# A change to a kernel

A Trainium2 kernel in raw Bass. Each change is traced through the code before it is run; then its result is given, and at the end why.

## The inputs

From the reference program:

~~~python
D_MODEL = 1024
BATCH = 1
SEQ = 256
DEPTH = 2
CONV_WIDTH = D_MODEL // 2
CONV_GROUPS = 8
CONV_KERNEL = 31
N_HEADS = 8
HEAD_DIM = 64
N_KV_HEADS = 2
GQA = N_HEADS // N_KV_HEADS
ATTN_WIDTH = N_HEADS * HEAD_DIM
KV_WIDTH = N_KV_HEADS * HEAD_DIM
MIX_WIDTH = CONV_WIDTH + ATTN_WIDTH
N_BRANCH = 3
IN_WIDTH = 2 * CONV_WIDTH + ATTN_WIDTH + 6 * KV_WIDTH + N_HEADS * N_BRANCH
CMP_BLOCK = 32
CMP_STRIDE = 16
CMP_HIDDEN = 256
SEL_BLOCK = 64
SEL_TOPK = 8
WINDOW = 512
Q_BLOCK = 128
FORCE_BONUS = 1e4
NEG_INF = -1e30
D_FF = 2816
N_EXPERTS = 8
TOP_K = 2
D_FF_EXPERT = 3584
N_DENSE = (DEPTH + 1) // 2
N_MOE = DEPTH // 2
EPS = 1e-6
kernel_name = "hymba_conformer_nsa_moe_block"
_drawn_inputs = setup_inputs
def setup_inputs(seed: int = 0) -> dict:
    key = jax.random.key(seed)
    ks = jax.random.split(key, 32)
    def nrm(k, shape, scale):
        return jax.random.normal(k, shape, jnp.float32) * scale
    L, Dh = DEPTH, HEAD_DIM
    return {
        "x": nrm(ks[0], (BATCH, SEQ, D_MODEL), 1.0),
        "attn_norm_g": 1.0 + nrm(ks[1], (L, D_MODEL), 0.02),
        "w_in": nrm(ks[2], (L, D_MODEL, IN_WIDTH), D_MODEL ** -0.5),
        "conv_dw_w": nrm(ks[3], (L, CONV_KERNEL, CONV_WIDTH), CONV_KERNEL ** -0.5),
        "conv_dw_b": nrm(ks[4], (L, CONV_WIDTH), 0.02),
        "conv_ln_g": 1.0 + nrm(ks[5], (L, CONV_WIDTH), 0.02),
        "conv_ln_b": nrm(ks[6], (L, CONV_WIDTH), 0.02),
        "q_norm_g": 1.0 + nrm(ks[7], (L, Dh), 0.02),
        "k_norm_g": 1.0 + nrm(ks[8], (L, N_BRANCH, Dh), 0.02),
        "cmp_pos_k": nrm(ks[9], (L, CMP_BLOCK, Dh), 0.1),
        "cmp_pos_v": nrm(ks[10], (L, CMP_BLOCK, Dh), 0.1),
        "cmp_k_w1": nrm(ks[11], (L, CMP_BLOCK * Dh, CMP_HIDDEN), (CMP_BLOCK * Dh) ** -0.5),
        "cmp_k_b1": nrm(ks[12], (L, CMP_HIDDEN), 0.02),
        "cmp_k_w2": nrm(ks[13], (L, CMP_HIDDEN, Dh), CMP_HIDDEN ** -0.5),
        "cmp_k_b2": nrm(ks[14], (L, Dh), 0.02),
        "cmp_v_w1": nrm(ks[15], (L, CMP_BLOCK * Dh, CMP_HIDDEN), (CMP_BLOCK * Dh) ** -0.5),
        "cmp_v_b1": nrm(ks[16], (L, CMP_HIDDEN), 0.02),
        "cmp_v_w2": nrm(ks[17], (L, CMP_HIDDEN, Dh), CMP_HIDDEN ** -0.5),
        "cmp_v_b2": nrm(ks[18], (L, Dh), 0.02),
        "w_out": nrm(ks[19], (L, MIX_WIDTH, D_MODEL), MIX_WIDTH ** -0.5),
        "ffn_norm_g": 1.0 + nrm(ks[20], (L, D_MODEL), 0.02),
        "dense_w1": nrm(ks[21], (N_DENSE, D_MODEL, D_FF), D_MODEL ** -0.5),
        "dense_w3": nrm(ks[22], (N_DENSE, D_MODEL, D_FF), D_MODEL ** -0.5),
        "dense_w2": nrm(ks[23], (N_DENSE, D_FF, D_MODEL), D_FF ** -0.5),
        "router_w": nrm(ks[24], (N_MOE, D_MODEL, N_EXPERTS), D_MODEL ** -0.5),
        "moe_w1": nrm(ks[25], (N_MOE, N_EXPERTS, D_MODEL, D_FF_EXPERT), D_MODEL ** -0.5),
        "moe_w3": nrm(ks[26], (N_MOE, N_EXPERTS, D_MODEL, D_FF_EXPERT), D_MODEL ** -0.5),
        "moe_w2": nrm(ks[27], (N_MOE, N_EXPERTS, D_FF_EXPERT, D_MODEL), D_FF_EXPERT ** -0.5),
    }
def setup_inputs(seed=0):
    import zlib
    import numpy as np
    out = dict(_drawn_inputs(seed))
    spreads = {}
    factors = {'q_norm_g': 2.689,
     'k_norm_g': 4.149,
     'cmp_pos_k': 3.113,
     'cmp_k_b1': 8.0,
     'cmp_k_b2': 6.557,
     'cmp_v_b1': 2.822,
     'cmp_v_b2': 3.737}
    for name, (base, spread) in spreads.items():
        noise = np.random.default_rng([zlib.crc32(name.encode()), seed]).standard_normal(out[name].shape)
        drawn = base * np.exp(spread * noise) if base else spread * noise
        out[name] = __import__('jax').numpy.asarray(drawn.astype(out[name].dtype))
    for name, factor in factors.items():
        out[name] = (out[name] * factor).astype(out[name].dtype)
    return out
~~~

## The kernel

This version passes the check below. Parts that the changes do not touch are left out, as marked.

~~~python
from contextlib import ExitStack
import concourse.bass as bass
from concourse import mybir
P = 128
BANK = 512
ALU = mybir.AluOpType
ACT = mybir.ActivationFunctionType
F32 = mybir.dt.float32
F32R = mybir.dt.float32r
I32 = mybir.dt.int32
AX_X = mybir.AxisListType.X
NEG = -1e30
EPS = 1e-6
def hymba_trunk(nc, x, w_in, cmp_k_w1, cmp_v_w1, w_out, dense_w1, dense_w3, dense_w2,
                moe_w1, moe_w3, moe_w2, small, rows, router, out):
    S, D = x.shape
# ... lines 17 to 21 left out
    CMP_BLOCK, CMP_STRIDE = 32, 16
    NCMP = (S - CMP_BLOCK) // CMP_STRIDE + 1
# ... lines 24 to 27 left out
    E, FE = moe_w1.shape[0], moe_w1.shape[2]
    NT = S // P
    KD = D // P
# ... lines 31 to 39 left out
    FCH = FE // BANK
    FB = BANK // P
    PAIR = 2
# ... lines 43 to 48 left out
        at += n
    NSM = at
    assert small.shape[2] == NSM
    SLOTS, SLOT, PIECE, RAW, SPLIT = 4, 8 * BANK, 4 * BANK, 7, 3
    DG = 2 * P
    NDG = FD // DG
    assert FD % DG == 0
    stream = []
    for l in range(L):
        stream += [("win", l, 0), ("win", l, 1), ("win", l, 3), ("win", l, 4), ("win", l, 2)]
        stream += [("cmp", l, 0), ("cmp", l, 1), ("wout", l, 0), ("wout", l, 1)]
        if l == 0:
            stream += [("d1", 0, 0), ("d3", 0, 0)]
            for g in range(1, NDG):
                stream += [("d1", 0, g), ("d3", 0, g), ("d2", 0, g - 1)]
            stream += [("d2", 0, NDG - 1)]
    slots = [key for key in stream if key[0][0] != "d"]
    pieces = [key for key in stream if key[0][0] == "d"]
    slot_of = {key: n for n, key in enumerate(slots)}
    halved = [key for key in slots if key[0] == "win" and key[2] < 2]
    turn_of = {key: len([o for o in slots[:n + 1] if o not in halved and slot_of[o] % SLOTS == n % SLOTS])
               for n, key in enumerate(slots)}
    piece_of = {key: n for n, key in enumerate(pieces)}
    BASE = len(pieces)
    expert_stream = [("e1", 0, 0), ("e1", 0, 1), ("e3", 0, 0), ("e3", 0, 1)]
    for c in range(1, FCH):
        expert_stream += [("e1", c, 0), ("e1", c, 1), ("e3", c, 0), ("e3", c, 1), ("e2", c - 1, 0), ("e2", c - 1, 1)]
    expert_stream += [("e2", FCH - 1, 0), ("e2", FCH - 1, 1)]
    XS = len(expert_stream)
    xplace = {key: m for m, key in enumerate(expert_stream)}
# ... lines 79 to 87 stand in the diff
        at = [0]
        for kind in KIND:
            at.append(at[-1] + (big if kind is BIG_UNIT else small))
        return at, big
    PIECES, SPLITS, LANDED = tally(XS, 2 * XS), tally(XS, 0), tally(16 * XS // RAW, 32 * XS // RAW)
    CHUNKS, BIG_CHUNKS, SMALL_CHUNKS = tally(FCH, FCH), tally(FCH, 0), tally(0, FCH)
    ONE, TWO, FOUR, XS_ADDS = tally(1, 1), tally(2, 2), tally(4, 4), tally(0, 2)
    SEL_AT = [0]
    for pair in range(TURNS):
        SEL_AT.append(SEL_AT[-1] + sum(NT * (1 if KIND[PAIR * pair + h] is BIG_UNIT else 2) for h in range(PAIR)))
    ctx = ExitStack()
    with ctx:
        def sb(name, shape, dt=F32):
            return ctx.enter_context(nc.sbuf_tensor(name, shape, dt))
        def sem(name):
            return ctx.enter_context(nc.semaphore(name))
        ring = sb("ring", [P, SLOTS * SLOT])
        SHIFT = 16
        assert SHIFT * 4 == 64
        scratch_phase = ExitStack()
        scratch = scratch_phase.enter_context(nc.sbuf_tensor("scratch", [P, 2 * SPLIT * PIECE + 2 * SHIFT], F32))
        scratch_phase.close()
        w_split = sb("w_split", [P, 2 * SPLIT * PIECE + 2 * SHIFT], F32R)
        x_sb = sb("x_sb", [P, NT, D])
        hn = sb("hn", [P, NT, D])
        hT = sb("hT", [P, KD, S])
        par = sb("par", [P, L, NSM])
        rows_sb = sb("rows_sb", [33, rows.shape[1]])
        router_sb = sb("router_sb", [P, KD, E])
        ident = sb("ident", [P, P])
        before = sb("before", [P, P])
# ... lines 119 to 139 left out
        rank_at = sb("rank_at", [P, E])
        half_ms = rv[:, 6:8, :]
        pos_tab = sb("pos_tab", [P, NT, PASSES * E + PAIR])
# ... lines 143 to 215 left out
        xe_hi = sb_e("xe_hi", [P, KD, PAIR * CAP], F32R)
        xe_lo = sb_e("xe_lo", [P, KD, PAIR * CAP], F32R)
        actT_hi, actT_lo = sb_e("actT_hi", [P, 2, BANK], F32R), sb_e("actT_lo", [P, 2, BANK], F32R)
        ye_hi, ye_lo = sb_e("ye_hi", [P, D], F32R), sb_e("ye_lo", [P, D], F32R)
        sel = sb_e("sel", [P, NT, PAIR * CAP], F32R)
# ... lines 221 to 274 left out
        hback_psum, h_hi_ready, h_split = sem("hback_psum"), sem("h_hi_ready"), sem("h_split")
        sg_ready, act_ready = sem("sg_ready"), sem("act_ready")
        actT_psum, actT_hi_ready, actT_ready = sem("actT_psum"), sem("actT_hi_ready"), sem("actT_ready")
        xs_ready, small_actT_ready, order_ready = sem("xs_ready"), sem("small_actT_ready"), sem("order_ready")
        sel_ready, selT_psum, selT_ready = sem("sel_ready"), sem("selT_psum"), sem("selT_ready")
        xe_psum, xe_ready = sem("xe_psum"), sem("xe_ready")
# ... lines 281 to 320 left out
        def nth(j, counts, n):
            at, each = counts
            if j is None:
                return n
            if isinstance(j, int):
                return at[j] + n
            pair, h = j
            return pair * (PAIR * each) + (at[UNITS] + h * each + n)
        def nth_pair(pair, n):
            if isinstance(pair, int):
                return pair * (2 * QB) + n
            return pair * (2 * QB) + (TURNS * (2 * QB) + n)
        def selected(pair):
            if isinstance(pair, int):
                return SEL_AT[pair + 1]
            return pair * (NT * PAIR) + (SEL_AT[TURNS] + NT * PAIR)
        def wait_raw(eng, t, j=None):
            eng.wait_ge(piece_arrived[t % RAW], nth(j, LANDED, 16 * (t // RAW + 1)))
        def freed(u, m):
            n = PIECES[0][u] + m - RAW
            v = max(o for o in range(UNITS) if PIECES[0][o] <= n)
            if KIND[v] is BIG_UNIT:
                return w_lo_ready, nth(v, SPLITS, BASE + n - PIECES[0][v] + 1)
# ... lines 344 to 366 left out
        QB = KD // 2
        XE_PART = ((0, 0), (0, 1), (1, 0), (1, 1), (0, 2), (0, 3), (1, 2), (1, 3))
        XE_BANK = (1, 3, 7, 0, 2, 1, 3, 7)
        XE_AFTER = {5: 1, 6: 2, 7: 3}
        HBACK_BANK, POS_BANK, COUNT0 = (3, 4, 6, 5), 1, 32
        PASS = E // PAIR
        block = ctx.enter_context(nc.Block())
        @block.sync
        def _(sp):
# ... lines 376 to 413 left out
            def stream_big(u):
                w = weights(0 if u == 0 else expert_at(COLUMN[u]))
# ... lines 416 to 422 left out
            def stream_small(u):
                w = [weights(expert_at(COLUMN[u] + a)) for a in range(2)]
# ... lines 425 to 430 left out
            for unit in range(1, UNITS):
                if KIND[unit] is BIG_UNIT:
                    stream_big(unit)
                else:
                    stream_small(unit)
            sp.wait_ge(trips_ready, 1)
            more = sp.value_load(trips_i[0:1, 0:1], min_val=0, max_val=PASS)
            with sp.If(more > 0):
                sp.wait_ge(w_used, BASE + PIECES[0][UNITS])
                with sp.Fori(0, E) as j:
                    w = weights(j)
                    for m, (kind, c, half) in enumerate(expert_stream):
                        sp.wait_ge(w_lo_ready, j * XS + (BASE + SPLITS[0][UNITS] + m - RAW + 1))
                        fetch(w, m, kind, c, half)
            for q in range(NT * NH):
                n, i = divmod(q, NT)
                sp.wait_ge(token_added, q + 1)
                sp.dma_start(out[i * P:(i + 1) * P, n * BANK:(n + 1) * BANK],
                             x_sb[:, i, n * BANK:(n + 1) * BANK]).then_inc(stored, 16)
            sp.wait_ge(stored, 16 * NT * NH)
        @block.gpsimd
        def _(pl):
            nc.gpsimd.memset(ident[:], 0.0).then_inc(const_step, 1)
            nc.gpsimd.memset(ones[:], 1.0).then_inc(const_step, 1)
            nc.gpsimd.memset(causal[:], 0.0).then_inc(const_step, 1)
            nc.gpsimd.memset(cmask[:], 1.0).then_inc(const_step, 1)
            nc.gpsimd.memset(cneg[:], 0.0).then_inc(const_step, 1)
            nc.gpsimd.memset(group_mean[:], 1.0 / HD).then_inc(const_step, 1)
            nc.gpsimd.memset(minus_half[:], -0.5).then_inc(const_step, 1)
            nc.gpsimd.memset(before[:], 1.0).then_inc(const_step, 1)
            nc.gpsimd.iota(iota_f[:], pattern=[[1, P]], base=0, channel_multiplier=0,
# ... lines 462 to 468 stand in the diff
            pl.wait_ge(const_step, 12)
            nc.gpsimd.memset(tie[:, 0:1], float(16 * S * E)).then_inc(tie_ready, 1)
            nc.gpsimd.affine_select(out=ident[:], in_=ident[:], compare_op=ALU.not_equal, fill=1.0, base=0,
                                    pattern=[[-1, P]], channel_multiplier=1).then_inc(const_ready, 1)
            nc.gpsimd.affine_select(out=causal[:, P:], in_=causal[:, P:], compare_op=ALU.is_ge, fill=NEG, base=0,
                                    pattern=[[-1, P]], channel_multiplier=1).then_inc(const_ready, 1)
            for m, fill in ((cmask, 0.0), (cneg, NEG)):
                nc.gpsimd.affine_select(out=m[:], in_=m[:], compare_op=ALU.is_ge, fill=fill,
                                        base=-(CMP_BLOCK - 1), pattern=[[P, NT], [-CMP_STRIDE, NCMP]],
                                        channel_multiplier=1).then_inc(const_ready, 1)
            nc.gpsimd.affine_select(out=before[:], in_=before[:], compare_op=ALU.is_ge, fill=0.0, base=-1,
                                    pattern=[[1, P]], channel_multiplier=-1).then_inc(const_ready, 1)
            for n, p0 in enumerate((0, HD)):
                pl.wait_ge(const_ready, 5 + n)
                blk = group_mean[p0:p0 + HD, HD - p0:2 * HD - p0]
                nc.gpsimd.memset(blk, 0.0).then_inc(const_ready, 1)
            pl.wait_ge(const_ready, 7)
            nc.gpsimd.memset(u[:, :, 0:PAD], 0.0).then_inc(pads_ready, 1)
            nc.gpsimd.memset(cp[:], 0.0).then_inc(pads_ready, 1)
            nc.gpsimd.memset(kcT[:], 0.0).then_inc(pads_ready, 1)
            for l in range(L):
                def norm(m):
                    for i in range(NT):
                        pl.wait_ge(ms_ready, NT * m + i + 1)
                        nc.gpsimd.tensor_tensor(rms[:, i:i + 1], ss[:, i:i + 1], minus_half[:, 0:1],
                                                ALU.pow).then_inc(rms_ready, 1)
                def squares(h):
                    pl.wait_ge(centred_ready, 2 * l + h + 1)
                    part = slice(2 * h, 2 * h + 2)
                    nc.gpsimd.tensor_tensor(u[:, part, PAD:], y[:, part, :], y[:, part, :],
# ... lines 499 to 540 left out
        def _(sc):
# ... lines 542 to 558 left out
            def high_part(t, j=None):
                wait_raw(sc, t, j)
                if t >= SPLIT:
                    if isinstance(j, int) and t < BASE + SPLIT and j > 0 and KIND[j - 1] is SMALL_UNIT:
                        sc.wait_ge(w_used, nth(j - 1, PIECES, t - SPLIT + 1))
                    else:
                        sc.wait_ge(w_used, nth(j, PIECES, t - SPLIT + 1))
# ... lines 566 to 775 left out
            def gathered(pair, q):
                sc.wait_ge(xe_psum, nth_pair(pair, q + 1))
                low, k = XE_PART[q]
                nc.scalar.copy((xe_hi, xe_lo)[low][:, 2 * k:2 * k + 2, :],
                               bank[XE_BANK[q]][:].rearrange("p (k s) -> p k s", k=2)).then_inc(xe_ready, 1)
            def scaled_high(j):
                sc.wait_ge(w_used, nth(j, PIECES, BASE))
                sc.wait_ge(selT_ready, nth(j, TWO, 0))
# ... lines 784 to 786 left out
            def own_slots(j):
                sc.wait_ge(selT_psum, nth(j, ONE, 1))
                nc.scalar.copy(selT[:], bank[7][:, 0:S]).then_inc(selT_ready, 1)
                nc.scalar.copy(slot_weight[:], bank[7][:, S:S + 1]).then_inc(selT_ready, 1)
            def silu(j, c):
                if c >= 2:
                    sc.wait_ge(act_ready, nth(j, CHUNKS, c - 1))
                nc.scalar.activation(sg[:, c % 2, :], bank[c % 2][:], ACT.Silu).then_inc(sg_ready, 1)
            def big_expert(j, following, first=False):
                def actT_high(c):
                    sc.wait_ge(actT_psum, nth(j, CHUNKS, c + 1))
                    nc.scalar.copy(actT_hi[:, c % 2, :], bank[4][:]).then_inc(actT_hi_ready, 1)
                done = SPLIT if first else 0
                for c in range(FCH):
                    e1_end = xplace["e1", c, 1]
                    while done <= min(e1_end + SPLIT, XS - 1):
                        high_part(BASE + done, j)
                        done += 1
                        if done == xplace["e3", 0, 0] + 1:
                            scaled_high(j)
                    if c >= 1:
                        actT_high(c - 1)
                    sc.wait_ge(w_used, nth(j, PIECES, BASE + e1_end + 1))
                    silu(j, c)
                    if c == 3:
                        own_slots(j)
                while done < xplace["e2", FCH - 1, 0]:
                    high_part(BASE + done, j)
                    done += 1
                if following is not None:
                    for q in range(3):
                        gathered(following, q)
# ... lines 819 to 825 stand in the diff
                scaled_high(u)
                for c in range(FCH):
                    sc.wait_ge(w_used, nth(u, PIECES, BASE + 2 * xplace["e1", c, 1] + 2))
                    silu(u, c)
                    if c >= 1:
# ... lines 831 to 847 stand in the diff
                for q in range(3):
                    gathered(TURNS, q)
                with sc.Fori(0, PASS) as pair:
                    nc.scalar.activation(cstat[:, 1:2], ones[:, 0:1], ACT.Silu)
                    for q in range(3, 2 * QB):
                        gathered(pair, q)
                    big_expert((pair, 0), None)
                    big_expert((pair, 1), pair + 1)
                for q in range(3, 2 * QB):
                    gathered(TURNS + PASS, q)
            scaled_high((more, 0))
        @block.vector
        def _(dv):
            steps = [0]
            def link(ins):
                steps[0] += 1
                ins.then_inc(dve_step, 1)
                dv.wait_ge(dve_step, steps[0])
            V = nc.vector
            def p_(l, name, i=0, n=1):
                return par[:, l, col[name] + i:col[name] + i + n]
            dv.wait_ge(const_ready, 7)
            dv.wait_ge(pads_ready, 3)
            def mean_square(m, i):
                dv.wait_ge(ss_ready, NH * (NT * m + i + 1))
                V.tensor_scalar(ss[:, i:i + 1], half_ms[:, i, 0:1], half_ms[:, i, 1:2], EPS, ALU.add,
                                ALU.add).then_inc(ms_ready, 1)
            def scaled_rows(m, i):
                dv.wait_ge(rms_ready, NT * m + i + 1)
                V.tensor_scalar(hn[:, i, :], x_sb[:, i, :], rms[:, i:i + 1], None, ALU.mult).then_inc(hn_ready, 1)
# ... lines 878 to 895 left out
            def gained(m, i, h=None):
                l, ffn = divmod(m, 2)
                gain = p_(l, "ffn_g" if ffn else "attn_g", 0, KD)
                for h in range(2) if h is None else (h,):
# ... lines 900 to 908 left out
            def low_part(t, j=None):
                dv.wait_ge(w_hi_ready, nth(j, SPLITS, t + 1))
# ... lines 911 to 1245 left out
            link(V.tensor_tensor(perm[:], rank[:].unsqueeze(1).to_broadcast([P, E, E]),
                                 rank_at[:].unsqueeze(2).to_broadcast([P, E, E]), ALU.is_equal))
# ... lines 1248 to 1252 left out
            def chosen_slots(column, slots):
                for i in range(NT):
                    V.tensor_scalar(sel[:, i, slots], iota_f[:, 0:slots.stop - slots.start],
                                    pos_tab[:, i, bass.ds(column, 1)], None, ALU.is_equal).then_inc(sel_ready, 1)
            def select(pair):
                for h in range(PAIR):
                    if not isinstance(pair, int):
                        chosen_slots(pair * PAIR + (E + h), slice(h * CAP, (h + 1) * CAP))
                    elif KIND[PAIR * pair + h] is BIG_UNIT:
                        chosen_slots(COLUMN[PAIR * pair + h], slice(h * CAP, (h + 1) * CAP))
                    else:
                        for a in range(2):
                            chosen_slots(COLUMN[PAIR * pair + h] + a, half_slots(2 * h + a))
            select(0)
# ... lines 1267 to 1294 left out
            def scaled_low(j):
                dv.wait_ge(selT_ready, nth(j, TWO, 0))
                for n in range(NH):
                    dv.wait_ge(ye_hi_ready, nth(j, TWO, n + 1))
# ... lines 1299 to 1302 left out
            def add_back(j, done=added):
                for q, b in enumerate(BACK):
                    n, i = divmod(q, NT)
                    dv.wait_ge(back_psum, nth(j, FOUR, q + 1))
                    add_to_x(b, i, n).then_inc(done, 1)
            def gated(j, c, e3_used):
                dv.wait_ge(sg_ready, nth(j, CHUNKS, c + 1))
                dv.wait_ge(w_used, e3_used)
                V.tensor_tensor(act[:, c % 2, :], sg[:, c % 2, :], bank[2 + c % 2][:], ALU.mult).then_inc(act_ready, 1)
            def big_expert(j, following, first=False):
                def actT_low(c):
                    dv.wait_ge(actT_hi_ready, nth(j, BIG_CHUNKS, c + 1))
                    V.tensor_tensor(actT_lo[:, c % 2, :], bank[4][:], actT_hi[:, c % 2, :].bitcast(F32),
                                    ALU.subtract).then_inc(actT_ready, 1)
                done = SPLIT if first else 0
                for c in range(FCH):
                    e1_end = xplace["e1", c, 1]
                    while done <= min(e1_end + SPLIT, XS - 1):
                        low_part(BASE + done, j)
                        done += 1
                        if done == xplace["e3", 0, 0] + 1:
                            scaled_low(j)
                    if c >= 1:
                        actT_low(c - 1)
                    if done < XS:
                        low_part(BASE + done, j)
                        done += 1
                    gated(j, c, nth(j, PIECES, BASE + xplace["e3", c, 1] + 1))
                    if c == 0 and not first:
                        add_back(j)
                    if c == 1 and isinstance(j, int) and j % PAIR == 0 and KIND[j + 1] is SMALL_UNIT:
                        whole_tokens(j + 1)
                    if c == 3 and following is not None:
                        dv.wait_ge(selT_psum, nth(j, ONE, 1))
                        select(following)
                while done <= xplace["e2", FCH - 1, 0]:
                    low_part(BASE + done, j)
                    done += 1
                actT_low(FCH - 1)
                low_part(BASE + xplace["e2", FCH - 1, 1], j)
            def whole_tokens(u):
                for half in range(2):
                    dv.wait_ge(xe_ready, nth_pair(u // PAIR, (half + 1) * QB))
# ... lines 1346 to 1352 stand in the diff
                for c in range(FCH):
# ... lines 1354 to 1364 stand in the diff
                for h in range(PAIR):
                    chosen_slots(E + h, slice(h * CAP, (h + 1) * CAP))
                with dv.Fori(0, PASS) as pair:
                    big_expert((pair, 0), None)
                    big_expert((pair, 1), pair + 1)
            scaled_low((more, 0))
            add_back((more, 0), token_added)
        @block.tensor
        def _(pe):
            T = nc.tensor
            pe.wait_ge(const_ready, 7)
            def keep_busy(b, n):
                for _ in range(n):
                    T.transpose(bank[b][:, 0:P], ident[:], ident[:])
            def transpose_rows(m, i, h=None):
                pe.wait_ge(hn_ready, NT * m + i + 1)
                for h in range(2) if h is None else (h,):
                    for k in range(4):
                        last = T.transpose(bank[TR_BANK[m % 2][2 * i + h]][:, k * P:(k + 1) * P],
                                           hn[:, i, (4 * h + k) * P:(4 * h + k + 1) * P], ident[:])
                    last.then_inc(hT_psum, 1)
            def product(dst, lhs, rhs, chunks, upper=None):
                for n, k in enumerate(chunks):
                    if upper and n == KD // 2:
                        pe.wait_ge(*upper)
                    last = T.matmul(dst, lhs(k), rhs(k), start=(n == 0), stop=(n == len(chunks) - 1))
                return last
            for l in range(L):
                if l > 0:
                    keep_busy(4, 12)
# ... lines 1395 to 1743 left out
                            first, end = g == 0 and f == 0, g == NDG - 1 and f == 1
                            c = slice(n * BANK, (n + 1) * BANK)
                            dst, r = bank[2 * n + i][:], slice(i * P, (i + 1) * P)
                            T.matmul(dst, dact_hi[:, g % 2, f, r], hi[:, f, c], start=first, stop=False)
                            T.matmul(dst, dact_hi[:, g % 2, f, r], lo[:, f, c], start=False, stop=False)
                            last = T.matmul(dst, dact_lo[:, g % 2, f, r], hi[:, f, c], start=False, stop=end)
                            if end and (n, i) == (NH - 1, 0):
                                last.then_inc(dense_done, 1)
                        last.then_inc(w_used, 1)
                    for g in range(NDG):
                        up("d1", g)
                        up("d3", g)
                        if g >= 1:
                            down(g - 1)
                    down(NDG - 1)
            keep_busy(2, 5)
            pe.wait_ge(chosen_ready, 1)
            chosen = rt[:, 5]
            T.matmul(bank[POS_BANK][:, COUNT0:COUNT0 + E], ones[:], chosen[:, 0, :], start=True, stop=False)
            T.matmul(bank[POS_BANK][:, COUNT0:COUNT0 + E], ones[:], chosen[:, 1, :], start=False, stop=True)
            T.matmul(bank[POS_BANK][:, 0:NT * E], before[:], chosen.rearrange("p i e -> p (i e)"), start=True,
                     stop=False).then_inc(back_psum, 4)
            T.matmul(bank[POS_BANK][:, E:2 * E], ones[:], chosen[:, 0, :], start=False, stop=True).then_inc(pos_psum, 1)
            def gather(q):
                (low, part), b = XE_PART[q], XE_BANK[q]
                src = (h_hi, h_lo)[low]
                for k in range(2):
                    kk = 2 * part + k
                    for i in range(NT):
                        last = T.matmul(bank[b][:, k * S:(k + 1) * S], src[:, i, kk * P:(kk + 1) * P],
# ... lines 1774 to 1780 stand in the diff
                    pe.wait_ge(h_split, 4)
                if q in XE_AFTER:
                    pe.wait_ge(xe_ready, XE_AFTER[q])
                gather(q)
            def scatter(j):
                pe.wait_ge(selT_ready, nth(j, TWO, 0))
                for q, b in enumerate(BACK):
                    n, i = divmod(q, NT)
                    if i == 0:
                        pe.wait_ge(ye_lo_ready, nth(j, TWO, n + 1))
                    r, c = slice(i * P, (i + 1) * P), slice(n * BANK, (n + 1) * BANK)
                    T.matmul(bank[b][:], selT[:, r], ye_hi[:, c], start=True, stop=False)
                    T.matmul(bank[b][:], selT[:, r], ye_lo[:, c], start=False, stop=True).then_inc(back_psum, 1)
            def transposes(j, c, copied):
                pe.wait_ge(act_ready, nth(j, CHUNKS, c + 1))
                if c >= 1:
                    pe.wait_ge(*copied(c - 1))
                for k in range(FB):
                    last = T.transpose(bank[4][:, k * P:(k + 1) * P], act[:, c % 2, k * P:(k + 1) * P], ident[:])
                last.then_inc(actT_psum, 1)
            def own_slots(pair, own, columns):
                pe.wait_ge(sel_ready, selected(pair))
                for i in range(NT):
                    T.transpose(bank[7][:, i * P:(i + 1) * P], sel[:, i, own].bitcast(F32), ident[:])
                width = CAP // len(columns)
                for i in range(NT):
                    for a, column in enumerate(columns):
                        last = T.matmul(bank[7][a * width:(a + 1) * width, S:S + 1],
                                        sel[:, i, own.start + a * width:own.start + (a + 1) * width].bitcast(F32),
                                        wgt_tab[:, i, bass.ds(column, 1)], start=(i == 0), stop=(i == NT - 1))
                last.then_inc(selT_psum, 1)
            def big_expert(j, pair, h, column, following, first=False):
                own = slice(h * CAP, (h + 1) * CAP)
                def copied(c):
                    return actT_ready, nth(j, BIG_CHUNKS, c + 1)
                def split_piece(kind, c, half, k):
                    t = BASE + xplace[kind, c, half]
                    pe.wait_ge(w_lo_ready, nth(j, SPLITS, t + 1))
                    return split_views(t, k)
                def up(kind, c):
                    dst = bank[(0 if kind == "e1" else 2) + c % 2][:]
                    if kind == "e1" and c >= 2:
                        pe.wait_ge(act_ready, nth(j, CHUNKS, c - 1))
                    for half in range(2):
                        if h == 0 and kind == "e1" and c == 0:
                            pe.wait_ge(xe_ready, nth_pair(pair, (half + 1) * QB))
# ... lines 1827 to 1833 left out
                def down(c, half):
                    pe.wait_ge(*copied(c))
                    hi, lo = split_piece("e2", c, half, 2)
                    for k in range(2):
                        f = slice((2 * half + k) * P, (2 * half + k + 1) * P)
                        start, end = c == 0 and half == 0 and k == 0, c == FCH - 1 and half == 1 and k == 1
# ... lines 1840 to 1844 left out
                    last.then_inc(w_used, 1)
                up("e1", 0)
                up("e3", 0)
                if not first:
                    scatter(j)
                for c in range(1, FCH):
                    up("e1", c)
                    transposes(j, c - 1, copied)
                    if c == 1 and not first:
                        pe.wait_ge(added, nth(j, FOUR, -3))
                    up("e3", c)
                    if c == 1 and not first:
                        pe.wait_ge(added, nth(j, FOUR, 0))
                    if c == FCH - 1 and following is not None:
                        pe.wait_ge(sel_ready, selected(following))
                        pe.wait_ge(act_ready, nth(j, CHUNKS, FCH - 1))
                        pe.wait_ge(selT_ready, nth(j, TWO, 2))
                        gather(0)
                        gather(1)
                        gather(2)
                    down(c - 1, 0)
                    if c == FCH - 1:
                        transposes(j, c, copied)
                    down(c - 1, 1)
                    if c == 2:
                        own_slots(pair, own, (column,))
                if following is not None:
                    for q in range(3, 2 * QB):
                        if q in XE_AFTER:
                            pe.wait_ge(xe_ready, nth_pair(following, XE_AFTER[q]))
# ... lines 1875 to 1881 stand in the diff
                def arrived(kind, c, half, k):
                    ts = [BASE + 2 * xplace[kind, c, half] + a for a in range(2)]
                    for t in ts:
                        wait_raw(pe, t, u)
                    return [raw(t).rearrange("p (k n) -> p k n", k=k) for t in ts]
                def up(kind, c):
                    b = (0 if kind == "e1" else 2) + c % 2
                    if kind == "e1" and c >= 2:
                        pe.wait_ge(act_ready, nth(u, CHUNKS, c - 1))
                    for half in range(2):
                        if kind == "e1" and c == 0:
                            pe.wait_ge(xs_ready, nth(u, XS_ADDS, half + 1))
                        w = arrived(kind, c, half, 4)
                        for k in range(4):
                            kk = 4 * half + k
                            for a in range(2):
                                mm = T.matmul(bank[b][half_slots(a), :], xs[:, kk, half_slots(a)], w[a][:, k, :],
                                              start=(kk == 0), stop=(kk == KD - 1))
                                if k == 3:
                                    mm.then_inc(w_used, 1)
                def down(c, half):
                    pe.wait_ge(*copied(c))
                    w = arrived("e2", c, half, 2)
                    for k in range(2):
                        f0 = (2 * half + k) * P
                        start, end = c == 0 and half == 0 and k == 0, c == FCH - 1 and half == 1 and k == 1
                        for n in range(NH):
                            for a in range(2):
                                mm = T.matmul(bank[5 + n][half_slots(a), :],
                                              actT[:, c % 2, f0 + a * SMALL:f0 + (a + 1) * SMALL],
                                              w[a][:, k, n * BANK:(n + 1) * BANK], start=start, stop=end)
                                if k == 1 and n == NH - 1:
                                    mm.then_inc(w_used, 1)
                up("e1", 0)
                up("e3", 0)
                scatter(u)
                for c in range(1, FCH):
                    up("e1", c)
                    transposes(u, c - 1, copied)
                    if c == 1:
                        pe.wait_ge(added, nth(u, FOUR, -3))
# ... lines 1923 to 1942 stand in the diff
                pe.wait_ge(sel_ready, SEL_AT[TURNS] + NT * PAIR)
                pe.wait_ge(act_ready, UNITS * FCH)
                pe.wait_ge(selT_ready, UNITS * 2)
                for q in range(2 * QB):
                    if q in XE_AFTER:
                        pe.wait_ge(xe_ready, TURNS * (2 * QB) + XE_AFTER[q])
                    gather(q)
                with pe.Fori(0, PASS) as pair:
                    for h in range(PAIR):
                        big_expert((pair, h), pair, h, pair * PAIR + (E + h), pair + 1 if h else None)
                pe.wait_ge(xe_ready, (TURNS + PASS + 1) * (2 * QB))
            scatter((more, 0))
def kernel(**inputs):
    import numpy as np
    import concourse.bacc as bacc
    from concourse import mybir as mb
    from concourse.bass_utils import run_bass_kernel_spmd
    a = {name: np.asarray(v) for name, v in inputs.items()}
    B, S, D = a["x"].shape
    L, P = a["w_in"].shape[0], 128
    HD, KV, G = 64, 2, 4
    def cols(v):
        return v.reshape(L, -1, P).transpose(0, 2, 1)
    def both(v):
        return np.concatenate([v, v], axis=2).transpose(0, 2, 1)
    def positions(v):
        return v.reshape(L, -1, 2, HD).transpose(0, 2, 3, 1).reshape(L, P, -1)
    def second(v):
        return v.reshape(L, -1, P, HD).transpose(0, 2, 1, 3).reshape(L, P, -1)
    taps = a["conv_dw_w"].transpose(0, 2, 1)
# ... lines 1973 to 1998 left out
~~~

## The check

Each version is built for the chip and then run in the instruction-level simulator with its race detector on. The run must end, and the outputs must be finite and agree with the reference within bounds. A version can fail by a data race, a semaphore race, a deadlock, NaN or inf, wrong values, a read of memory that it has not written, or a refusal by the build. The simulator fills memory that was never written with NaN and refuses most reads of bytes that still belong to an earlier tile. The race detector takes semaphore waits and drains, with what follows from them, as order. Queue order serves between TensorE's matmuls and transposes, except in the row-tile case below; on another engine it does not order a compute instruction's write after an earlier compute instruction's read, whatever the distance. It also counts as data races, when nothing orders them, two engines on one PSUM bank and 32-partition quadrant, reads included; two matmuls from different row tiles of one tiling mode into one bank and quadrant; and two Pool instructions in which different Q7 cores both read or both write the same 16 partitions, the cores being counted from each operand's start partition. A wait on an engine's compute instruction covers its earlier compute instructions. Most reads of SBUF or PSUM bytes last written under another tensor's name are refused, padding included.

## Change 1, to the kernel above

~~~diff
--- before.py
+++ after.py
@@ -79,9 +79,9 @@
     assert E % PAIR == 0 and PAIR * CAP == S and XS % RAW == 0 and XS % SPLIT == 0 and BASE % SPLIT == 0
     SMALL = CAP // 2
     BIG_UNIT, SMALL_UNIT = ("big",), ("small",)
-    KIND = (BIG_UNIT, BIG_UNIT, SMALL_UNIT, BIG_UNIT, BIG_UNIT, SMALL_UNIT)
+    KIND = (BIG_UNIT, SMALL_UNIT, BIG_UNIT, BIG_UNIT, SMALL_UNIT, BIG_UNIT)
     UNITS, TURNS = len(KIND), len(KIND) // PAIR
-    COLUMN = (0, 1, 2, 4, 5, 6)
+    COLUMN = (0, 4, 1, 2, 6, 3)
     BIGS = KIND.count(BIG_UNIT)
     assert BIGS + 2 * (UNITS - BIGS) == E and UNITS % PAIR == 0 and E == 8
     def tally(big, small):
@@ -462,7 +462,7 @@
                            allow_small_or_imprecise_dtypes=True).then_inc(const_step, 1)
             nc.gpsimd.iota(eidx[:], pattern=[[0, NT], [1, E]], base=0, channel_multiplier=0,
                            allow_small_or_imprecise_dtypes=True).then_inc(const_step, 1)
-            nc.gpsimd.iota(rank_at[:], pattern=[[2, 2], [4, 2], [1, 2]], base=0, channel_multiplier=0,
+            nc.gpsimd.iota(rank_at[:], pattern=[[1, E]], base=0, channel_multiplier=0,
                            allow_small_or_imprecise_dtypes=True).then_inc(const_step, 1)
             nc.gpsimd.iota(tie[:], pattern=[[-1, E]], base=0, channel_multiplier=0,
                            allow_small_or_imprecise_dtypes=True).then_inc(const_step, 1)
@@ -819,7 +819,7 @@
                 high_part(BASE + xplace["e2", FCH - 1, 0], j)
                 actT_high(FCH - 1)
                 high_part(BASE + xplace["e2", FCH - 1, 1], j)
-            def small_pair(u):
+            def small_pair(u, following):
                 def small_actT(c):
                     sc.wait_ge(actT_psum, nth(u, CHUNKS, c + 1))
                     nc.scalar.copy(actT[:, c % 2, :], bank[4][:]).then_inc(small_actT_ready, 1)
@@ -831,17 +831,21 @@
                         small_actT(c - 1)
                     if c == 3:
                         own_slots(u)
+                if following is not None:
+                    for q in range(3):
+                        gathered(following, q)
                 small_actT(FCH - 1)
             for q in range(3):
                 gathered(0, q)
-            for u in range(UNITS):
-                if u % PAIR == 0:
+            for unit in range(UNITS):
+                if unit % PAIR == 0:
                     for q in range(3, 2 * QB):
-                        gathered(u // PAIR, q)
-                if KIND[u] is BIG_UNIT:
-                    big_expert(u, (u + 1) // PAIR if u % PAIR and u + 1 < UNITS else None, u == 0)
+                        gathered(unit // PAIR, q)
+                following = (unit + 1) // PAIR if unit % PAIR and unit + 1 < UNITS else None
+                if KIND[unit] is BIG_UNIT:
+                    big_expert(unit, following, unit == 0)
                 else:
-                    small_pair(u)
+                    small_pair(unit, following)
             sc.wait_ge(trips_ready, 1)
             more = sc.value_load(trips_i[0:1, 0:1], min_val=0, max_val=PASS)
             with sc.If(more > 0):
@@ -1346,7 +1350,7 @@
                     part = slice(None), slice(4 * half, 4 * half + 4), slice(u % PAIR * CAP, (u % PAIR + 1) * CAP)
                     V.tensor_tensor(xs[:, 4 * half:4 * half + 4, :], xe_hi[part].bitcast(F32),
                                     xe_lo[part].bitcast(F32), ALU.add).then_inc(xs_ready, 1)
-            def small_pair(u):
+            def small_pair(u, following):
                 if u % PAIR == 0:
                     whole_tokens(u)
                 scaled_low(u)
@@ -1354,11 +1358,15 @@
                     gated(u, c, nth(u, PIECES, BASE + 2 * xplace["e3", c, 1] + 2))
                     if c == 0:
                         add_back(u)
+                    if c == 3 and following is not None:
+                        dv.wait_ge(selT_psum, nth(u, ONE, 1))
+                        select(following)
             for unit in range(UNITS):
+                following = (unit + 1) // PAIR if unit % PAIR and unit + 1 < UNITS else None
                 if KIND[unit] is BIG_UNIT:
-                    big_expert(unit, (unit + 1) // PAIR if unit % PAIR and unit + 1 < UNITS else None, unit == 0)
+                    big_expert(unit, following, unit == 0)
                 else:
-                    small_pair(unit)
+                    small_pair(unit, following)
             more = dv.value_load(trips_i[0:1, 0:1], min_val=0, max_val=PASS)
             with dv.If(more > 0):
                 dv.wait_ge(selT_psum, UNITS)
@@ -1774,7 +1782,7 @@
                                         sel[:, i, :], start=(i == 0), stop=(i == NT - 1))
                 last.then_inc(xe_psum, 1)
             keep_busy(2, 3)
-            pe.wait_ge(sel_ready, NT * PAIR)
+            pe.wait_ge(sel_ready, selected(0))
             pe.wait_ge(h_hi_ready, 4)
             for q in range(2 * QB):
                 if q == 2:
@@ -1875,7 +1883,7 @@
                         gather(q)
                 down(FCH - 1, 0)
                 down(FCH - 1, 1)
-            def small_pair(u):
+            def small_pair(u, following):
                 own = slice(u % PAIR * CAP, (u % PAIR + 1) * CAP)
                 def copied(c):
                     return small_actT_ready, nth(u, SMALL_CHUNKS, c + 1)
@@ -1923,20 +1931,32 @@
                     up("e3", c)
                     if c == 1:
                         pe.wait_ge(added, nth(u, FOUR, 0))
+                    if c == FCH - 1 and following is not None:
+                        pe.wait_ge(sel_ready, selected(following))
+                        pe.wait_ge(act_ready, nth(u, CHUNKS, FCH - 1))
+                        pe.wait_ge(selT_ready, nth(u, TWO, 2))
+                        gather(0)
+                        gather(1)
+                        gather(2)
                     down(c - 1, 0)
                     if c == FCH - 1:
                         transposes(u, c, copied)
                     down(c - 1, 1)
                     if c == 2:
                         own_slots(u // PAIR, own, (COLUMN[u], COLUMN[u] + 1))
+                if following is not None:
+                    for q in range(3, 2 * QB):
+                        if q in XE_AFTER:
+                            pe.wait_ge(xe_ready, nth_pair(following, XE_AFTER[q]))
+                        gather(q)
                 down(FCH - 1, 0)
                 down(FCH - 1, 1)
             for unit in range(UNITS):
+                following = (unit + 1) // PAIR if unit % PAIR and unit + 1 < UNITS else None
                 if KIND[unit] is BIG_UNIT:
-                    big_expert(unit, unit // PAIR, unit % PAIR, COLUMN[unit], (unit + 1) // PAIR if unit % PAIR and unit + 1 < UNITS else None,
-                               unit == 0)
+                    big_expert(unit, unit // PAIR, unit % PAIR, COLUMN[unit], following, unit == 0)
                 else:
-                    small_pair(unit)
+                    small_pair(unit, following)
             pe.wait_ge(trips_ready, 1)
             more = pe.value_load(trips_i[0:1, 0:1], min_val=0, max_val=PASS)
             with pe.If(more > 0):
~~~

### Trace

1. The hunks in order.
 - KIND becomes B,S,B,B,S,B and COLUMN becomes 0,4,1,2,6,3. All tallies and SEL_AT follow.
 - The `rank_at` iota becomes plain 0..7.
 - Scalar `small_pair` gains `following` and three `gathered` calls on banks 1, 3 and 7. The loop variable is renamed to `unit`.
 - Vector `small_pair` gains `select(following)` at c == 3, and its loop passes `following`.
 - The first tensor wait becomes `selected(0)`.
 - Tensor `small_pair` gains gathers 0..2 in the last chunk and 3..7 after it. Its loop passes `following`.

2. Column map. The old iota value is 2a+4b+c, so columns 0..7 held ranks 0,1,4,5,2,3,6,7. Old big columns 0,1,4,5 were ranks 0..3. The new iota is the identity: big columns 0,1,2,3 are ranks 0..3, and small columns 4,5 and 6,7 are ranks 4..7. `COLUMN[u] + a` gives 4,5 for unit 1 and 6,7 for unit 4. Every column is covered once, and column 0 is still unit 0, which matches `weights(0 if u == 0 ...)`. The lines that form positions and overflow are left out; no printed line ties a capacity to an old column number.

3. Tallies. FCH = 3584/512 = 7, so XS = 4 + 36 + 2 = 42. BASE = 3*11 = 33. PIECES at = 0,42,126,168,210,294,336. SPLITS at = 0,42,42,84,126,126,168. XS_ADDS at = 0,0,2,2,2,4,4. SEL_AT: pair 0 is 2+4 = 6, pair 1 is 4, pair 2 is 4+2 = 6, giving 0,6,10,16. `select(0)` makes two increments for column 0 and four for columns 4 and 5, so it reaches 6, and `pe.wait_ge(sel_ready, selected(0))` waits for 6. The old constant 4 would have been short. The final branch waits for 16+4 = 20, which two more `chosen_slots` of two each reach.

4. Can `xs` be missing for unit 1? It has u % PAIR == 1, so vector `small_pair` does not form it. `big_expert(0)` does at c == 1, since `KIND[j + 1] is SMALL_UNIT`. It waits for `xe_ready` 4 and 8, which scalar delivers before its own `big_expert(0)`. `xs_ready` goes to 1 and 2, and the tensor engine waits for 0+1 and 0+2. Unit 4 forms its own and waits for `xe_ready` 20 and 24; `xs_ready` goes to 3 and 4, as awaited. Written before each read.

5. Is overwriting `xs` in unit 4 safe against unit 1's matmuls? Vector waits for `xe_ready` 20, produced after gathers of pair 2, which the tensor engine issues in unit 3, after unit 1. The wait on a TensorE instruction covers its earlier ones. Ordered.

6. `select(1)` in unit 1 overwrites `sel`. Its readers are the pair 0 gathers and `own_slots` of units 0 and 1. Vector waits for `selT_psum` 2, raised by the last matmul of unit 1's `own_slots` at c == 2. All readers precede it on the tensor queue. The two `pe.wait_ge(sel_ready, selected(1))` users need 10; `select(1)` adds 4 to 6. No stall: tensor reaches that wait only at c == 6, while vector needs only chunk 3 and the earlier `own_slots`.

7. Banks of the new gathers in unit 1, c == 6. Gathers 0 and 1 write banks 1 and 3, last holding chunk 5. The wait for `act_ready` 7+6 = 13 means chunk 5 was multiplied, which also followed its Silu. Gather 2 writes bank 7, last holding the unit's selT; `selT_ready` 2+2 = 4 means both scalar copies are done. Chunk 6 sits in banks 0 and 2, so its Silu and multiply do not touch these banks. Clean.

8. Gathers 3 and 4 write banks 0 and 2. Is chunk 6 still read there? `transposes(u, 6)` ran before and waits for `act_ready` 14, so both reads have ended. Gathers 5, 6, 7 reuse banks 1, 3, 7 after `xe_ready` 8+1, 8+2, 8+3, the copies of gathers 0, 1, 2. Each overwrite has its wait.

9. Does scalar block that chain? At c == 6 it runs `silu(6)`, then `small_actT(5)`. Both need only tensor work issued before or beside the gathers: `up e1 6` and `transposes(5)`. Then come three `gathered`, needing `xe_psum` 9..11 from the early gathers, then `small_actT(6)`. Tensor needs `small_actT(5)` for `down(5, ...)`, the three copies for gathers 5..7, and `small_actT(6)` only for `down(6, 0)`. Each is supplied in that order. A cycle would need a copy behind `small_actT(6)`; gathered 3..7 are behind it, but no tensor wait before `down(6)` asks for more than three. No deadlock.

10. Do the copies of pair 1 overwrite `xe_hi` and `xe_lo` early? Readers are unit 0's matmuls and vector's `whole_tokens(1)`. The matmuls precede the gathers. The vector adds raise `xs_ready`, which tensor awaited before the gathers, and scalar awaits `xe_psum`. Transitively ordered.

11. Unit 2 is big with h == 0 after a small unit. Its e1 chunk 0 writes bank 0, whose gather 3 may be uncopied. It waits for `xe_ready` 8+4 before the first half and 8+8 before the second, so banks 0, 2, 1, 3 and 7 are all copied before later use.

12. Split buffers across a small unit. For j = 2, t = BASE, scalar waits for w_used at[1]+33-3+1 = 73, which is the use of unit 0's piece 39 (42+31 = 73). The three start pieces wait for 73, 74, 75, the last being the end of unit 0. For j = 5, at[4] = 210 plays the same part after unit 3. After t = BASE+3 the wait uses at[2] = 126, plus BASE+1, the new unit's first use. Correct.

13. Raw slots. 42 is a multiple of 7, so slots keep their phase across 42 or 84 pieces. LANDED adds 96 per big and 192 per small unit. `freed` picks the owner v from PIECES, and its big branch counts SPLITS. Its small branch is left out; the printed part depends on no order of kinds.

14. First scatter now falls in a small unit. `scatter(1)` needs `selT_ready` 2, `back_psum` starts at 4, and `added` is awaited at 1 and 4 while `add_back(1)` raises it to 4. These indices equal those of a big unit 1.

15. The last unit is now big. Vector waits for `selT_psum` 6 before rewriting `sel`. Tensor waits for `act_ready` 42 and `selT_ready` 12 before gathering. `xe_psum` orders the copies after unit 5's reads of xe. Sync waits for w_used BASE+336 before refetching; its w_lo_ready base is BASE+168. The extra passes keep natural order in both weights and columns E+h.

16. Weighing. No race, stall or unwritten read emerged. The riskiest new access is the gathers inside a small unit over banks 1, 3, 7, then 0 and 2. `act_ready` 13, `selT_ready` 4, `act_ready` 14 and the XE_AFTER waits close it. What remains is left-out position code that might depend on column order. The forecast is a pass.

Verdict before the run: it passes the check (chance of passing: 88 in 100).

### Result

The version passed the check. It also gave the right result on a Trainium2 chip.

## Why change 1 passed

A near version failed with a data race:

~~~text
RaceCondition: Single-core race (core 0)
READ(sel) without proper synchronization with prior op WRITE(sel) which is DVE instruction #594, but this READ is only synchronized with DVE instructions through #593.
Prior Instruction I-5231 : DVE TensorScalarPtr out=[dt.float32r@sel_set+192:[[512, 128], [1, 64]]] in=[dt.float32@iota_f_set:[[128, 128], [1, 64]], dt.float32@pos_tab_set+5:[[36, 128], [1, 1]]] op0=AluOpType.is_equal reverse0=False op1=AluOpType.bypass reverse1=False apply_transpose=False is_tensor_scalar_addr=False is_scalar_tensor_tensor=False is_tensor_tensor_scan=False negate_second_output=False  update:S[sel_ready]++1
[cut]
~~~

From that version to this one:

~~~diff
--- before.py
+++ after.py
@@ -1783,5 +1783,5 @@
                 last.then_inc(xe_psum, 1)
             keep_busy(2, 3)
-            pe.wait_ge(sel_ready, NT * PAIR)
+            pe.wait_ge(sel_ready, selected(0))
             pe.wait_ge(h_hi_ready, 4)
             for q in range(2 * QB):
~~~

The easiest place to break is the first gather. With `KIND` starting big, small, `select(0)` makes 2 increments of `sel_ready` for column 0 and 2 each for columns 4 and 5, or 6 in all. `gather(q)` reads the whole width, `sel[:, i, :]`, so it needs all six writes. `pe.wait_ge(sel_ready, selected(0))` waits for `SEL_AT[1]` = 6.

The near version kept `NT * PAIR` = 4, which was exact while the first two units were both big. Its message fits. The unordered write goes to `sel_set+192`, 64 wide, from `pos_tab_set+5`: column 5, i = 0, the fifth increment. The read was synchronized only through #593, while the write is #594. The printed part of the message names no reading instruction; likely it is the first gather's matmul, since that wait is the only line that differs. The rule comes from the task's check and the message: a read on one engine must be ordered by a wait covering the write on another. The Trainium skill also says that the engines run in parallel and meet only through semaphores.

The later gathers inside the small unit are held by `selected(1)` = 10, `act_ready` 13 and 14, `selT_ready` 4 and the `XE_AFTER` waits. The near version's behaviour on a chip is not shown.

The trace in hindsight. The forecast was right. Step 3 decided it: it counted 6 increments for pair 0 and noted that "The old constant 4 would have been short", which is exactly the near version's fault. Steps 6 to 11 recount correctly: `selT_psum` 2, `act_ready` 13 and 14, `xe_ready` 9 to 11, then 12 and 16. Step 16 names the small-unit gathers as the riskiest access and leaves out the first wait. Step 2 rested on left-out position code, and step 13 on the left-out small branch of `freed`. The passing check and the right result on the chip settle both doubts for the input that was run; the extra-pass branch is settled only if that input entered it, which is not shown.

To carry over. When units of different kinds are reordered, recount each producer's semaphore increments for every group, and check each consumer's wait that was written as a constant, the first group's wait included.
